# A change to a kernel

A Trainium2 kernel in raw Bass. Each change is traced through the code before it is run; then its result is given, and at the end why.

## The inputs

From the reference program:

~~~python
D_MODEL = 2048
BATCH = 1
SEQ = 256
DEPTH = 2
N_META = 16
CHUNK = 64
Q_BLOCK = 128
NORM_EPS = 1e-6
A_HEADS = 8
A_HEAD_DIM = 128
A_Q_RANK = 512
A_KV_RANK = 256
IDX_HEADS = 16
IDX_DIM = 64
TOPK_MAX = 256
TOPK_FRAC = 4
B_HEADS = 8
B_HEAD_DIM = 128
CONV_K = 4
C_HEADS = 8
C_QK_DIM = 256
C_V_DIM = 512
ROT_BASE = 10000.0
D_FF = -(-8 * D_MODEL // (3 * 256)) * 256
A_WIDTH = A_HEADS * A_HEAD_DIM
B_WIDTH = B_HEADS * B_HEAD_DIM
HY_IN_SIZES = (A_Q_RANK, A_KV_RANK, IDX_DIM, IDX_HEADS, 3 * B_WIDTH, B_WIDTH, B_HEADS, B_HEADS)
HY_IN_COLS = sum(HY_IN_SIZES)
C_QK_WIDTH = C_HEADS * C_QK_DIM
C_V_WIDTH = C_HEADS * C_V_DIM
RET_IN_SIZES = (C_QK_WIDTH, C_QK_WIDTH, C_V_WIDTH, C_V_WIDTH)
RET_IN_COLS = sum(RET_IN_SIZES)
N_EVEN = (DEPTH + 1) // 2
N_ODD = DEPTH // 2
kernel_name = 'hybrid_dsa_gdn_retention_trunk'
_drawn_inputs = setup_inputs
def setup_inputs(seed: int = 0) -> dict:
    key = jax.random.key(seed)
    keys = iter(jax.random.split(key, 32))
    f32 = jnp.float32
    def normal(shape, scale):
        return jax.random.normal(next(keys), shape, f32) * scale
    def gain(shape):
        return 1.0 + normal(shape, 0.02)
    ne, no = N_EVEN, N_ODD
    a_log = jnp.log(jax.random.uniform(next(keys), (ne, B_HEADS), f32, 1.0, 16.0))
    dt = jnp.exp(jax.random.uniform(next(keys), (ne, B_HEADS), f32,
                                    math.log(1e-3), math.log(1e-1)))
    return {
        'x': normal((BATCH, SEQ, D_MODEL), 1.0),
        'meta_tokens': normal((N_META, D_MODEL), 1.0),
        'mix_norm_pre': gain((DEPTH, D_MODEL)),
        'mix_norm_post': gain((DEPTH, D_MODEL)),
        'ffn_norm_pre': gain((DEPTH, D_MODEL)),
        'ffn_norm_post': gain((DEPTH, D_MODEL)),
        'hy_w_in': normal((ne, D_MODEL, HY_IN_COLS), D_MODEL ** -0.5),
        'dsa_q_norm': gain((ne, A_Q_RANK)),
        'dsa_w_uq': normal((ne, A_Q_RANK, A_WIDTH), A_Q_RANK ** -0.5),
        'dsa_w_qidx': normal((ne, A_Q_RANK, IDX_HEADS * IDX_DIM), A_Q_RANK ** -0.5),
        'dsa_kv_norm': gain((ne, A_KV_RANK)),
        'dsa_w_ukv': normal((ne, A_KV_RANK, 2 * A_WIDTH), A_KV_RANK ** -0.5),
        'dsa_kidx_norm': gain((ne, IDX_DIM)),
        'gdn_conv_w': normal((ne, CONV_K, 3 * B_WIDTH), CONV_K ** -0.5),
        'gdn_a_log': a_log,
        'gdn_dt_bias': dt + jnp.log(-jnp.expm1(-dt)),
        'gdn_o_norm': gain((ne, B_HEAD_DIM)),
        'hy_w_out': normal((ne, A_WIDTH + B_WIDTH, D_MODEL), (A_WIDTH + B_WIDTH) ** -0.5),
        'ret_w_in': normal((no, D_MODEL, RET_IN_COLS), D_MODEL ** -0.5),
        'ret_w_out': normal((no, C_V_WIDTH, D_MODEL), C_V_WIDTH ** -0.5),
        'ffn_w_gate': normal((DEPTH, D_MODEL, D_FF), D_MODEL ** -0.5),
        'ffn_w_up': normal((DEPTH, D_MODEL, D_FF), D_MODEL ** -0.5),
        'ffn_w_down': normal((DEPTH, D_FF, D_MODEL), D_FF ** -0.5),
    }
def setup_inputs(seed=0):
    import zlib
    import numpy as np
    out = dict(_drawn_inputs(seed))
    spreads = {}
    factors = {'ffn_norm_post': 2.968, 'dsa_kv_norm': 4.69, 'gdn_o_norm': 8.0}
    for name, (base, spread) in spreads.items():
        noise = np.random.default_rng([zlib.crc32(name.encode()), seed]).standard_normal(out[name].shape)
        drawn = base * np.exp(spread * noise) if base else spread * noise
        out[name] = jnp.asarray(drawn.astype(out[name].dtype))
    for name, factor in factors.items():
        out[name] = (out[name] * factor).astype(out[name].dtype)
    return out
~~~

## The kernel

This version passes the check below. Parts that the changes do not touch are left out, as marked.

~~~python
from contextlib import ExitStack
import numpy as np
import concourse.bass as bass
from concourse import mybir
F32 = mybir.dt.float32
F32R = mybir.dt.float32r
ACT = mybir.ActivationFunctionType
ALU = mybir.AluOpType
AX = mybir.AxisListType
P = 128
D = 2048
META = 16
SEQ = 256
T = META + SEQ
KC = D // P
DFF = 5632
HEADS = 8
EPS = 1e-6
BLK = [(0, 128), (128, 128), (256, 16)]
ROW = [(0, 128), (128, 256), (384, 272)]
ROWS_W = 656
TOPK = 64
IDX_HEADS = 16
IDX_DIM = 64
CH = 91
NCH = 3
# ... lines 27 to 32 left out
MASKED = -1.0e30
NONCAUSAL = -3.0e38
TAKEN = -3.4e38
TAKEN_EDGE = -3.3e38
def stage_table():
    table, at = {}, [0, 0, 0]
# ... lines 39 to 47 left out
        at = [x + y for x, y in zip(at, sizes)]
    return table
LAG = 3
INDEX_Q = (12, 24, 12)
def head_at(i):
# ... lines 53 to 58 stand in the diff
    return 6 * a + 22, 11 * a + 48, 6 * a + 28, 3 * a + 11
EARLY_K = [0, 1, 2, 3, 4, 8, 9, 10, 11, 12, 13, 14]
LATE_K = [5, 6, 7, 15]
# ... lines 62 to 80 left out
class Steps:
    def __init__(self, sem, names):
        self.sem, self.names = sem, names.split()
    def after(self, name, rnd=0):
        return rnd * len(self.names) + (self.names.index(name) + 1)
def trunk(nc, a, out):
    ctx = ExitStack()
    st = stage_table()
    with ctx:
        def sb(name, shape, dt=F32, c=ctx):
            return c.enter_context(nc.sbuf_tensor(name, shape, dt))
        def sem(name):
            return ctx.enter_context(nc.semaphore(name))
# ... lines 94 to 104 left out
        ident = sb("ident", [P, P])
# ... lines 106 to 113 left out
        with ExitStack() as early:
            q_index = sb("q_index", [P, 8, T], F32, early)
        with ExitStack() as first:
# ... lines 117 to 119 left out
            cq_lo = sb("cq_lo", [P, 4, T], F32R, first)
            ckv_hi = sb("ckv_hi", [P, 2, 3 * P], F32R, first)
            ckv_lo = sb("ckv_lo", [P, 2, 3 * P], F32R, first)
# ... lines 123 to 129 stand in the diff
            gb8 = sb("gb8", [HEADS, 2, LP], F32, first)
            gsel = sb("gsel", [HEADS, 2, LP], F32, first)
            decay8 = sb("decay8", [HEADS, 4], F32, first)
# ... lines 133 to 136 left out
            gate = sb("gate", [P, T], F32, first)
            kq = sb("kq", [P, 4, LP], F32, first)
            dec = sb("dec", [P, LP], F32, first)
            state = sb("state", [P, P], F32, first)
# ... lines 141 to 146 left out
            v_h = sb("v_h", [P, 3, P], F32, first)
            dsa_s = sb("dsa_s", [P, ROWS_W], F32, first)
            p_t = sb("p_t", [P, 432], F32, first)
# ... lines 150 to 161 left out
        def carve(cursor, shape):
            n = int(np.prod(shape[1:]))
            part = flat[0:shape[0], cursor[0]:cursor[0] + n]
# ... lines 165 to 170 stand in the diff
        at = carve(c2, [CH, NCH, CH])
        at_l = carve(c2, [CH, NCH, CH])
        qk = carve(c2, [CH, NCH, CH])
# ... lines 174 to 192 left out
        ps = ctx.enter_context(nc.psum_tensor("ps", [P, 8, 512], F32))
        BK_SUM, BK_D0, BK_D1, BK_0, BK_1, BK_2, BK_3 = 2, 2, 3, 4, 5, 6, 7
# ... lines 195 to 197 left out
        const_in = sem("const_in")
# ... lines 199 to 204 left out
        drained = sem("drained")
# ... lines 206 to 216 left out
        mid_ready = sem("mid_ready")
        mid_hi_ready = sem("mid_hi_ready")
        mid_lo_ready = sem("mid_lo_ready")
# ... lines 220 to 230 stand in the diff
        CV = Steps(sem("conv_dve"), "t00 t01 t02 t03 t10 t11 t12 t13 t20 t21 t22 t23")
        CA = Steps(sem("conv_act"), "silu0 silu1 silu2 gate")
        DP = Steps(sem("dsa_pe"), "logits turned attended")
        DV = Steps(sem("dsa_dve"), "scored maxed recips y_lo")
        DA = Steps(sem("dsa_act"), "values exped probs turned y_hi")
        GP = Steps(sem("gdn_pe"), "sums spread scores turned tm0 "
                   + " ".join(f"y{i} z{i} zt{i}" for i in range(1, LEVELS - 1))
                   + f" y{LEVELS - 1} zt{LEVELS - 1} w v0 k0 v1 k1 v2 o2")
        GA = Steps(sem("gdn_act"), "squared ln rnorm decayed decmat tm0 "
                   + " ".join(f"y{i}" for i in range(1, LEVELS)) + " w vn0 vn1 vn2")
        GV = Steps(sem("gdn_dve"), "select kq kb arg masked mats at0 tt0 rows "
                   + " ".join(f"tm{i} tt{i}" for i in range(1, LEVELS - 1)) + f" tt{LEVELS - 1} s0 s1")
        GG = Steps(sem("gdn_pool"), " ".join(f"lev{i}" for i in range(1, LEVELS)))
        FP = Steps(sem("gate_pe"), "osum")
        FA = Steps(sem("gate_act"), "o ln rnorm y_hi")
        FV = Steps(sem("gate_dve"), "om0 om1 y_lo")
        RP = Steps(sem("ret_pe"), "vt0 vt1 vt2 vt3 scores o osum")
        RV = Steps(sem("ret_dve"), "s s2 recip gr y y_lo")
        RA = Steps(sem("ret_act"), "dmask vr0 vr1 vr2 vr3 g0 g1 osq g2 rooted g3 y_hi")
        RG = Steps(sem("ret_pool"), "q k pair sum")
# ... lines 251 to 269 left out
        def _(sp):
            sp.dma_start(gains[:], a["gains"]).then_inc(gains_in, 16)
            sp.dma_start(raw[:, 0], a["w_latent"][0]).then_inc(piece_in[0], 16)
            for i in range(4):
                sp.dma_start(h[:, 4 * i:4 * i + 4, :], a["x_t"][:, 4 * i:4 * i + 4, :]).then_inc(h_in[i], 16)
                if i == 0:
                    sp.dma_start(ones[:], a["ones"]).then_inc(ones_in, 16)
                if i == 1:
                    sp.dma_start(raw[:, 1], a["w_latent"][1]).then_inc(piece_in[1], 16)
            sp.dma_start(ident[:], a["ident"]).then_inc(const_in, 16)
            sp.dma_start(lat_gain[:, :], a["lat_gain"]).then_inc(const_in, 16)
            sp.dma_start(levels[:], a["levels"]).then_inc(const_in, 16)
# ... lines 282 to 287 stand in the diff
            base = st["latent"][0]
            with sp.Fori(1, 4) as i:
                for s in range(2):
                    load(s, FULL, a["w_latent"][ds1(2 * i + s)], base + 2 * i + s)
# ... lines 292 to 311 left out
            def ffn(layer):
                for half in range(2):
                    n = 2 * layer + half
                    base = st[f"up{n}"][0]
# ... lines 316 to 318 left out
                    base = st[f"down{n}"][0]
# ... lines 320 to 323 left out
            sp.wait_ge(products, st["up0"][1])
            sp.dma_start(rope[:], a["rope"]).then_inc(const1_in, 16)
            sp.dma_start(lg[:], a["log_gamma"]).then_inc(const1_in, 16)
            base = st["ret_in"][0]
            with sp.Fori(0, 6 * HEADS) as i:
                for s in range(2):
                    load(s, FULL, a["w_ret_in"][ds1(2 * i + s)], base + 2 * i + s)
            base = st["ret_out"][0]
            with sp.Fori(0, KC) as i:
                for s in range(2):
                    load(s, FULL, a["w_ret_out"][ds1(2 * i + s)], base + 2 * i + s)
            ffn(1)
            for k0, k1 in ((0, 4), (4, 8), (8, 12), (12, 14), (14, 16)):
# ... lines 337 to 343 stand in the diff
            return [(0, P), (T - P, P), (P, T - 2 * P)] if FROM[norm] == 0 else [(META, P), (T - P, P)]
        def square_slot(norm, k):
# ... lines 346 to 348 left out
        def _(pe):
            def mm(o, lhs, rhs, start, stop):
                return nc.tensor.matmul(o, lhs, rhs, start=start, stop=stop)
            def multiply(o, slot, w0, n, xh, xl, start=True, stop=True, before=None, behind=None, piece=None):
# ... lines 353 to 367 left out
            def open_tile(piece, tile):
                pe.wait_ge(lo_ready, 2 * piece + 1)
                if not (isinstance(tile, int) and tile < 2):
                    pe.wait_ge(drained, tile - 1)
            def sum_of(norm, k):
# ... lines 373 to 377 left out
                mm(ps[:, BK_SUM, t0:T], ones[:], square_slot(norm, k), first,
                   isinstance(k, int) and k == KC - 1).then_inc(summed, 1)
# ... lines 380 to 411 left out
            def fresh_pair(base, tile0, norm, t0):
                behind = 1 if norm else 10
                pe.wait_ge(lo_ready, 2 * base + 1)
                for k in range(KC + behind):
# ... lines 416 to 424 left out
                    if norm == 0 and k < KC:
                        half = fresh_lo(norm, k, t0)
# ... lines 427 to 434 left out
                    if norm and k < KC:
                        half = fresh_lo(norm, k, t0)
# ... lines 437 to 439 left out
            def from_x(stage, n_pairs, norm=None, t0=0):
                base, _, tile0 = st[stage]
# ... lines 442 to 459 left out
                with pe.Fori(start, n_pairs) as i:
                    for s in range(2):
                        open_tile(base + 2 * i + s, tile0 + 2 * i + s)
                        multiply(ps[:, s, t0:T], s, 0, KC, xh, xl, piece=base + 2 * i + s).then_inc(products, 1)
            def out_proj(stage, n_sub, n_chunks, width, src_hi, src_lo, t0, norm, ready):
                base, _, tile0 = st[stage]
                def tile(i, s, fresh):
                    for sub in range(n_sub):
                        slot = (n_sub * s + sub) % 2
                        if sub == 0:
                            open_tile(base + n_sub * (2 * i + s), tile0 + 2 * i + s)
                        else:
                            pe.wait_ge(lo_ready, 2 * (base + n_sub * (2 * i + s) + sub) + 1)
                        multiply(ps[:, s, t0:T], slot, 0, n_chunks,
# ... lines 474 to 476 left out
                                 piece=base + n_sub * (2 * i + s) + sub).then_inc(products, 1)
# ... lines 478 to 489 left out
            pe.wait_ge(const_in, CONSTS0)
            pe.wait_ge(cleared, 1)
            def part(i, s, k0, k1):
# ... lines 493 to 495 left out
                last = multiply(ps[:, s % 2, 0:T], s % 2, k0, k1 - k0, lambda k: x_hi[:, k0 + k],
                                lambda k: x_lo[:, k0 + k], k0 == 0, k1 == KC, piece=piece + s)
# ... lines 498 to 514 stand in the diff
                multiply(ps[:, 0, 0:T], 0, 0, 4, lambda k: cq_hi[:, k], lambda k: cq_lo[:, k]).then_inc(products, 1)
            def dsa_kv(i):
                piece, _, tile, _ = dsa_at(i)
# ... lines 518 to 520 left out
                for b in range(3):
                    o = ps[:, BK_D0, b * P:(b + 1) * P]
# ... lines 523 to 529 left out
            def dsa_logits(i):
                pe.wait_ge(drained, dsa_at(i)[2] + 2)
                pe.wait_ge(DA.sem, DA.after("values", i))
                for b, (q0, n) in enumerate(BLK):
                    keys = ROW[b][1]
# ... lines 535 to 725 left out
            pe.wait_ge(LA.sem, LA.after("squared"))
            for k in range(4):
                mm(ps[:, BK_D1, 0:T], ones[:], q_index[:, k], k == 0, k == 3)
# ... lines 729 to 739 stand in the diff
            pe.wait_ge(LV.sem, LV.after("lo"))
            for t in range(8):
                open_tile(INDEX_Q[0] + t // 4, INDEX_Q[2] + t)
                if t % 4 == 2:
                    pe.wait_ge(lo_ready, 2 * (INDEX_Q[0] + t // 4) + 2)
                multiply(ps[:, t % 2, 0:T], t // 4, 4 * (t % 4), 4, lambda k: cq_hi[:, k], lambda k: cq_lo[:, k]
                         ).then_inc(products, 1)
            pe.wait_ge(drained, INDEX_Q[2] + 8)
            def columns():
                pe.wait_ge(LV.sem, LV.after("scan2"))
                for w in range(2):
                    for n in range(NCH):
                        c0 = (w * NCH + n) * HEADS
                        last = nc.tensor.transpose(ps[0:CH, BK_2, c0:c0 + HEADS], gb8[:, w, n * CH:(n + 1) * CH],
                                                   ident[0:HEADS, 0:HEADS])
# ... lines 755 to 761 stand in the diff
                piece, _, tile, _ = LAST_AT[f"mix{n}"]
                if k0 == 0:
                    open_tile(piece, tile)
# ... lines 765 to 868 left out
            base, _, tile0 = st["ret_in"]
# ... lines 870 to 928 left out
        def _(act):
# ... lines 930 to 939 left out
            def split_next(stage, i, q, per_round, width, parts=(0, 1)):
                base, sig, _ = st[stage]
# ... lines 942 to 1065 left out
            act.wait_ge(const_in, CONSTS0)
            act.wait_ge(drained, 8)
            nc.scalar.activation(q_index[:, 0:7], lat[:, 0:7], ACT.Square).then_inc(LA.sem, 1)
            act.wait_ge(LP_.sem, LP_.after("summed"))
            for r, (bank, width) in enumerate(((BK_D1, 4 * P), (BK_0, 2 * P), (BK_1, P))):
                last = nc.scalar.activation(kq[:, 1 + r, 0:T], ps[:, bank, 0:T], ACT.Sqrt, scale=1.0 / width,
                                            bias=eps_col[:, 0:1])
            last.then_inc(LA.sem, 1)
            split_head(0, 2)
            act.wait_ge(LV.sem, LV.after("norm_q"))
            nc.scalar.activation(cq_hi[:], lat[:, 0:4], ACT.Copy).then_inc(LA.sem, 1)
            act.wait_ge(LV.sem, LV.after("norm_kv"))
            nc.scalar.activation(ckv_hi[:, :, 0:T], lat[:, 4:6], ACT.Copy).then_inc(LA.sem, 1)
            split_head(0, 3)
            split_head(0, 4)
            def take_index(t):
                act.wait_ge(products, INDEX_Q[1] + t + 1)
                act.wait_ge(drained, INDEX_Q[2] + t)
                nc.scalar.activation(q_index[:, t], ps[:, t % 2, 0:T], ACT.Copy).then_inc(drained, 1)
            act.wait_ge(LV.sem, LV.after("shifted"))
# ... lines 1086 to 1088 left out
            split_hi(INDEX_Q[0] // 2 + 1, FULL, 1, INDEX_Q[1] - 1)
            act.wait_ge(LV.sem, LV.after("abs"))
# ... lines 1091 to 1093 left out
            split_hi(INDEX_Q[0] // 2 + 2, FULL, 0, INDEX_Q[1] + 2, 2)
            act.wait_ge(LA.sem, LA.after("exp"))
            nc.scalar.activation(gsel[:, 1, 0:T], gsel[:, 1, 0:T], ACT.Ln, bias=eps_col[0:HEADS, 1:2]).then_inc(LA.sem, 1)
            take_index(4)
            take_index(5)
            nc.scalar.activation(decay8[:, 2:3], decay8[:, 0:1], ACT.Exp).then_inc(LA.sem, 1)
# ... lines 1100 to 1116 stand in the diff
                    if s < 2:
                        act.wait_ge(GV.sem, GV.after("kq", g))
                    else:
                        act.wait_ge(GP.sem, GP.after("turned", g))
                nc.scalar.activation(qkv[:, s, 0:T], conv_acc[:, s], ACT.Silu).then_inc(CA.sem, 1)
            def gate_of(i, f):
                act.wait_ge(drained, head_at(i)[2] + 4)
                if f is not None:
                    act.wait_ge(FV.sem, FV.after("om1", f))
                nc.scalar.activation(gate[:], r_post[:], ACT.Silu).then_inc(CA.sem, 1)
# ... lines 1127 to 1130 left out
            def dsa_exp(i):
                act.wait_ge(DV.sem, DV.after("maxed", i))
                for b, (q0, n) in enumerate(BLK):
                    c0, keys = ROW[b]
                    last = nc.scalar.activation(dsa_s[0:n, c0:c0 + keys], dsa_s[0:n, c0:c0 + keys], ACT.Exp,
                                                bias=mx[0:n, b:b + 1], accum_out=rs[0:n, b:b + 1])
                last.then_inc(DA.sem, 1)
            def dsa_probs(i):
                act.wait_ge(DV.sem, DV.after("recips", i))
                for b, (q0, n) in enumerate(BLK):
                    c0, keys = ROW[b]
# ... lines 1142 to 1144 left out
            def dsa_turned(i):
                act.wait_ge(DP.sem, DP.after("turned", i))
                nc.scalar.activation(p_t[:, 0:416], ps[:, BK_D0, 0:416], ACT.Copy)
                nc.scalar.activation(p_t[0:16, 416:432], ps[0:16, BK_D0, 416:432], ACT.Copy).then_inc(DA.sem, 1)
            def dsa_y(i):
                act.wait_ge(DP.sem, DP.after("attended", i))
                apart()
                nc.scalar.activation(y_hi[:, ds1(i), :], ps[:, BK_D1, 0:T], ACT.Copy).then_inc(DA.sem, 1)
# ... lines 1153 to 1155 left out
                act.wait_ge(GP.sem, GP.after("sums", i))
# ... lines 1157 to 1412 left out
            base, _, tile0 = st["ret_in"]
# ... lines 1414 to 1420 left out
            def ret_round(i, last):
# ... lines 1422 to 1430 left out
                for s in range(12):
# ... lines 1432 to 1453 left out
                    if s == 11:
                        silu_g(2)
                        act.wait_ge(RP.sem, RP.after("osum", i))
                        nc.scalar.activation(ret_r[:], ps[:, BK_2, 0:SEQ], ACT.Sqrt, scale=1.0 / (4 * P),
                                             bias=eps_col[:, 0:1]).then_inc(RA.sem, 1)
# ... lines 1459 to 1467 left out
        def _(dve):
# ... lines 1469 to 1575 left out
            def take_tile(i, s):
# ... lines 1577 to 1579 left out
                if s < 3:
                    V.tensor_tensor(conv_in[:, s, 3:3 + T], ps[:, s % 2, 0:T], r_pre[:], ALU.mult
                                    ).then_inc(drained, 1)
                else:
                    if not first:
                        dve.wait_ge(CA.sem, CA.after("gate", i - 1))
                    V.tensor_tensor(r_post[:], ps[:, s % 2, 0:T], r_pre[:], ALU.mult).then_inc(drained, 1)
            def conv(i, s, taps):
                for k in taps:
                    if k == 0:
                        dve.wait_ge(drained, head_at(i)[2] + s + 1)
                        if not (isinstance(i, int) and i == 0):
# ... lines 1592 to 1594 left out
                    else:
                        dve.wait_ge(CV.sem, CV.after(f"t{s}{k - 1}", i))
                        V.scalar_tensor_tensor(conv_acc[:, s], conv_in[:, s, k:k + T], conv_w[:, ds1(i), s, k:k + 1],
# ... lines 1598 to 1603 stand in the diff
            split_lo_part(0, 2, range(4))
            dve.wait_ge(LV.sem, LV.after("recip"))
            for k in range(4):
                last = V.scalar_tensor_tensor(lat[:, k], lat[:, k], lat_gain[:, k:k + 1], kq[:, 1, 0:T],
                                              ALU.mult, ALU.mult)
            last.then_inc(LV.sem, 1)
            V.scalar_tensor_tensor(kidx[:], lat[:, 6], lat_gain[:, 6:7], kq[:, 3, 0:T], ALU.mult, ALU.mult)
            for k in range(4, 6):
                last = V.scalar_tensor_tensor(lat[:, k], lat[:, k], lat_gain[:, k:k + 1], kq[:, 2, 0:T],
                                              ALU.mult, ALU.mult)
            last.then_inc(LV.sem, 1)
            dve.wait_ge(LA.sem, LA.after("hi_kv"))
            V.tensor_tensor(cq_lo[:], lat[:, 0:4], cq_hi[:], ALU.subtract)
            V.tensor_tensor(ckv_lo[:, :, 0:T], lat[:, 4:6], ckv_hi[:, :, 0:T], ALU.subtract).then_inc(LV.sem, 1)
# ... lines 1618 to 1622 left out
            V.tensor_copy(gb8[:, 1, 0:T], lat[32:32 + HEADS, 7]).then_inc(LV.sem, 1)
            take_tile(0, 3)
            dve.wait_ge(LV.sem, LV.after("shifted"))
            V.tensor_scalar(gsel[:, 0, 0:T], gsel[:, 0, 0:T], decay8[:, 1:2], None, ALU.add).then_inc(LV.sem, 1)
            dve.wait_ge(LV.sem, LV.after("dt"))
            V.tensor_scalar(gb8[:, 0, 0:T], gsel[:, 0, 0:T], 0.0, None, ALU.max).then_inc(LV.sem, 1)
            V.scalar_tensor_tensor(gsel[:, 1, 0:T], gsel[:, 0, 0:T], -1.0, gsel[:, 0, 0:T], ALU.mult, ALU.min
                                   ).then_inc(LV.sem, 1)
# ... lines 1631 to 1633 left out
            V.tensor_scalar(gb8[:, 1, 0:T], gb8[:, 1, 0:T], 1.0, None, ALU.add).then_inc(LV.sem, 1)
            dve.wait_ge(LV.sem, LV.after("one"))
            V.reciprocal(gb8[:, 1, 0:T], gb8[:, 1, 0:T]).then_inc(LV.sem, 1)
# ... lines 1637 to 1639 left out
            V.tensor_tensor(gb8[:, 0, 0:T], gb8[:, 0, 0:T], gsel[:, 1, 0:T], ALU.add).then_inc(LV.sem, 1)
            dve.wait_ge(LA.sem, LA.after("a_exp"))
            V.tensor_scalar(decay8[:, 3:4], decay8[:, 2:3], -1.0, None, ALU.mult).then_inc(LV.sem, 1)
            dve.wait_ge(LV.sem, LV.after("nea"))
            V.tensor_scalar(gsel[:, 0, 0:T], gb8[:, 0, 0:T], decay8[:, 3:4], None, ALU.mult).then_inc(LV.sem, 1)
            dve.wait_ge(LV.sem, LV.after("decay"))
            for n in range(NCH):
                c = slice(n * CH, (n + 1) * CH)
                V.tensor_tensor_scan(gb8[:, 0, c], ones[0:HEADS, 0:CH], gsel[:, 0, c], 0.0, ALU.mult, ALU.add
# ... lines 1649 to 1692 stand in the diff
                dve.wait_ge(products, dsa_at(i)[1] + 1)
                V.tensor_copy(q_h, ps[:, 0, 0:T]).then_inc(drained, 1)
            def dsa_take_k(i):
                dve.wait_ge(products, dsa_at(i)[1] + 2)
                V.tensor_copy(k_h, ps[:, 1, 0:T]).then_inc(drained, 1)
            def dsa_score(i):
                dve.wait_ge(DP.sem, DP.after("logits", i))
                for b, (q0, n) in enumerate(BLK):
                    c0, keys = ROW[b]
                    src = ps[0:n, BK_D0, 128 * b:128 * b + keys] if b < 2 else ps[0:n, BK_D1, 0:keys]
# ... lines 1703 to 1705 left out
                dve.wait_ge(DV.sem, DV.after("scored", i))
                for b, (q0, n) in enumerate(BLK):
                    c0, keys = ROW[b]
# ... lines 1709 to 1722 left out
            def bank(b):
# ... lines 1724 to 1726 left out
            def gdn_select(i):
                V.tensor_scalar(gsel[:], gb8[:], ident[0:HEADS, ds1(i)], None, ALU.mult).then_inc(GV.sem, 1)
# ... lines 1729 to 1760 left out
                dve.wait_ge(GV.sem, GV.after("at0", i))
# ... lines 1762 to 1778 left out
                dve.wait_ge(CA.sem, CA.after("gate", i))
# ... lines 1780 to 1798 left out
                        dve.wait_ge(LP_.sem, LP_.after("columns"))
# ... lines 1800 to 2008 left out
            base, sig, tile0 = st["ret_in"]
            def ret_finish(i):
                dve.wait_ge(RV.sem, RV.after("recip", i))
# ... lines 2012 to 2024 left out
            def ret_round(i):
                first = isinstance(i, int) and i == 0
                for s in range(12):
# ... lines 2028 to 2048 left out
                    elif s < 8:
                        if s > 4:
                            dve.wait_ge(RP.sem, RP.after(f"vt{s - 5}", i))
                        V.tensor_tensor(v_t, tile, r_pre[:], ALU.mult).then_inc(drained, 1)
                    else:
                        V.tensor_tensor(ret_g[:, s - 8], ps[:, s % 2, META:T], r_pre[:, META:T], ALU.mult
                                        ).then_inc(drained, 1)
# ... lines 2056 to 2077 left out
        def _(pool):
            G = nc.gpsimd
            G.memset(eps_col[:, 0:1], EPS)
            G.memset(eps_col[:, 1:2], 1.0)
            G.memset(scratch[:], 1.0)
            G.memset(ckv_hi[:, :, T:3 * P].bitcast(F32), 0.0)
            G.memset(ckv_lo[:, :, T:3 * P].bitcast(F32), 0.0)
            G.memset(conv_in[:, :, 0:3], 0.0)
            G.memset(qkv[:, :, T:LP], 0.0)
# ... lines 2087 to 2103 stand in the diff
                if l == 1:
                    pool.wait_ge(GV.sem, GV.after("tt0", i))
                else:
                    pool.wait_ge(GP.sem, GP.after(f"y{l - 1}", i))
# ... lines 2108 to 2125 stand in the diff
            def square_sum(norm):
                t0 = FROM[norm]
                def add(k, slot):
                    pool.wait_ge(squared, KC * norm + k + 1)
                    if isinstance(k, int) and k == 0:
                        G.tensor_copy(sq_sum[:, t0:T], sq[:, slot, t0:T]).then_inc(summed, 1)
                    else:
                        pool.wait_ge(summed, KC * norm + k)
                        G.tensor_tensor(sq_sum[:, t0:T], sq_sum[:, t0:T], sq[:, slot, t0:T], ALU.add
# ... lines 2135 to 2145 left out
            with pool.Fori(0, HEADS) as i:
                for s, (dst, t0) in enumerate(((q_rot, META), (k_rot, 0))):
                    pool.wait_ge(drained, tile0 + 12 * i + 2 * s + 2)
                    G.tensor_tensor(dst[:, 0], rot_a[:, 0, t0:T], dst[:, 0], ALU.subtract)
                    G.tensor_tensor(dst[:, 1], rot_a[:, 1, t0:T], dst[:, 1], ALU.add).then_inc(RG.sem, 1)
                pool.wait_ge(RA.sem, RA.after("osq", i))
                G.tensor_tensor(ret_sq[:, 0:2], ret_sq[:, 0:2], ret_sq[:, 2:4], ALU.add).then_inc(RG.sem, 1)
                pool.wait_ge(RG.sem, RG.after("pair", i))
                G.tensor_tensor(ret_sq[:, 0], ret_sq[:, 0], ret_sq[:, 1], ALU.add).then_inc(RG.sem, 1)
# ... lines 2155 to 2161 left out
def kernel(**inputs):
# ... lines 2163 to 2171 left out
    arrays = {
# ... lines 2173 to 2191 left out
    def pairs(m):
# ... lines 2193 to 2197 left out
    arrays["gains"] = np.stack([by_chunk(n) for n in norms], 1)
    kn = g["dsa_kidx_norm"][0]
    arrays["lat_gain"] = np.concatenate([by_chunk(g["dsa_q_norm"][0]), by_chunk(g["dsa_kv_norm"][0]),
                                         np.concatenate([kn, kn])[:, None], g["gdn_o_norm"][0][:, None]], 1)
    cw = g["gdn_conv_w"][0].reshape(4, 3, HEADS, P)
    arrays["conv_w"] = cw.transpose(3, 2, 1, 0)
    arrays["decay8"] = np.stack([g["gdn_a_log"][0], g["gdn_dt_bias"][0]], 1)
    arrays["ones"] = np.ones((P, P), np.float32)
    arrays["ident"] = np.eye(P, dtype=np.float32)
# ... lines 2207 to 2212 stand in the diff
    log_gamma = np.log(1.0 - 2.0 ** (-5.0 - np.arange(HEADS)))
    arrays["log_gamma"] = np.tile(log_gamma.astype(np.float32), (P, 1))
    rel = np.full((P, 416), 1.0e9, np.float32)
    for (c0, q0, nq), (k0, nk) in zip(RROW, BLK):
        dist = (META + q0 + np.arange(nq))[None, :] - (k0 + np.arange(nk))[:, None]
        rel[:nk, c0:c0 + nq] = np.where(dist >= 0, dist, 1.0e9)
    arrays["rel"] = rel
    arrays = {k: np.ascontiguousarray(v) for k, v in arrays.items()}
# ... lines 2221 to 2228 left out
~~~

## The check

Each version is built for the chip and then run in the instruction-level simulator with its race detector on. The run must end, and the outputs must be finite and agree with the reference within bounds. A version can fail by a data race, a semaphore race, a deadlock, NaN or inf, wrong values, a read of memory that it has not written, or a refusal by the build. The simulator fills memory that was never written with NaN and refuses most reads of bytes that still belong to an earlier tile.

## Change 1, to the kernel above

~~~diff
--- before.py
+++ after.py
@@ -53,6 +53,15 @@
     if isinstance(i, int) and i < LAG:
         return [(8, 16, 8, 4), (14, 32, 20, 7), (18, 40, 24, 9)][i]
     return 6 * i + 6, 11 * i + 18, 6 * i + 12, 3 * i + 3
+HALF0, LAST2, FOLD0, FOLD2, FULL1 = 0, 8, 10, 11, 12
+N_DOTS = FULL1 + IDX_HEADS
+INDEX_AT = {(1, s): (2 * s, 2 * s + 1) for s in range(6)}
+INDEX_AT.update({(1, s): (FULL1 + s - 6,) for s in range(6, 16)})
+INDEX_AT.update({(2, s): (FULL1 + 10 + 2 * s, FULL1 + 11 + 2 * s) for s in range(3)})
+TOP_AT = {(1, 8 + m): (0, m) for m in range(TOPK // 8)}
+TOP_AT.update({(2, 4 + m): (1, m) for m in range(TOPK // 8)})
+def scored_after(c):
+    return c + 1 if c < LAST2 else c - 3
 def dsa_at(a):
     if isinstance(a, int) and a > HEADS - LAG:
         return LAST_AT[f"dsa{a}"]
@@ -123,7 +132,10 @@
             kidx = sb("kidx", [P, T], F32, first)
             bias = sb("bias", [P, ROWS_W], F32, first)
             lat_gain = sb("lat_gain", [P, 8], F32, first)
-            widx = sb("widx", [P, 3, IDX_HEADS], F32, first)
+            widx = sb("widx", [P, IDX_HEADS], F32, first)
+            widx0 = sb("widx0", [P, IDX_HEADS // 2], F32, first)
+            fold = sb("fold", [P, 90], F32, first)
+            fold_w = sb("fold_w", [P, 2, 16], F32, first)
             levels = sb("levels", [CH, LEVELS, CH], F32, first)
             upto = sb("upto", [CH, CH], F32, first)
             conv_w = sb("conv_w", [P, HEADS, 3, 4], F32, first)
@@ -165,6 +177,8 @@
             cursor[0] += n
             assert cursor[0] <= KC * T
             return part if len(shape) == 2 else part.rearrange("p (x y) -> p x y", x=shape[1])
+        q_some = [gate[:, 0:2 * P], v_h[:, 1:3, :].rearrange("p c t -> p (c t)")]
+        q_last = state[:, :]
         c1 = [0]
         lat = carve(c1, [P, 8, T])
         c2 = [0]
@@ -220,11 +234,12 @@
         out_done = sem("out_done")
         LA = Steps(sem("lat_act"), "squared rooted hi_q hi_kv beta_exp exp ln a_exp decayed")
         LP_ = Steps(sem("lat_pe"), "summed index_w columns")
-        LV = Steps(sem("lat_dve"), "recip norm_q norm_kv lo shifted dt max abs one packed softplus nea decay "
+        LV = Steps(sem("lat_dve"), "pairs recip norm_q norm_kv lo shifted dt max abs one packed softplus nea decay "
                    "scan0 scan1 scan2 widx cols01 cols3")
         dots = sem("dots")
         relued = sem("relued")
         scored = sem("scored")
+        packed = sem("packed")
         TV = Steps(sem("top_dve"), " ".join(f"m{i} r{i}" for i in range(TOPK // 8)) + " chosen")
         causal = sem("causal")
         bias_done = sem("bias_done")
@@ -282,6 +297,7 @@
             sp.dma_start(upto[:], a["upto"]).then_inc(const_in, 16)
             sp.dma_start(conv_w[:], a["conv_w"]).then_inc(const_in, 16)
             sp.dma_start(decay8[:, 0:2], a["decay8"]).then_inc(const_in, 16)
+            sp.dma_start(fold[:], a["fold"]).then_inc(const_in, 16)
             def load(slot, width, src, piece):
                 sp.wait_ge(lo_ready, 2 * (piece - 1))
                 sp.dma_start(raw[:, slot, 0:width], src).then_inc(piece_in[slot], 16)
@@ -337,7 +353,7 @@
                 sp.wait_ge(h_ready, 3 * KC + k1)
                 sp.dma_start(out[:, k0:k1, :], h[:, k0:k1, META:T]).then_inc(out_done, 16)
             sp.wait_ge(out_done, 5 * 16)
-        CONSTS0 = 6 * 16
+        CONSTS0 = 7 * 16
         CONSTS1 = 2 * 16
         FROM = [0, 0, 0, 0, 0, META, META, META]
         def token_blocks(norm):
@@ -498,17 +514,34 @@
                 if k1 == KC:
                     last.then_inc(products, 1)
             def index_pair(i, slot):
-                if not isinstance(i, int) or i not in (1, 2) or (i == 2 and slot >= 8):
-                    return
-                for c in range(2 * slot, 2 * slot + 2):
-                    c += 2 * IDX_HEADS * (i - 1)
-                    b, n_head = divmod(c, IDX_HEADS)
-                    q0, n = BLK[b]
-                    half = IDX_DIM * (n_head % 2)
+                for c in INDEX_AT.get((i, slot), ()) if isinstance(i, int) else ():
                     if c >= 2:
                         pe.wait_ge(relued, c - 1)
-                    mm(ps[0:n, BK_D0 + c % 2, 0:ROW[b][1]], q_index[half:half + IDX_DIM, n_head // 2, q0:q0 + n],
-                       kidx[half:half + IDX_DIM, 0:ROW[b][1]], True, True).then_inc(dots, 1)
+                    bank = BK_D0 + c % 2
+                    if c < FOLD0:
+                        half = slice(IDX_DIM * (c % 2), IDX_DIM * (c % 2) + IDX_DIM)
+                        if c < LAST2:
+                            o, q, keys = ps[:, bank, 0:P], q_some[c // 4][half, c // 2 % 2 * P:c // 2 % 2 * P + P], P
+                            pe.wait_ge(packed, 4 * (c // 2) + 4)
+                        else:
+                            o, q, keys = ps[:, bank, 0:T], q_last[half, :], T
+                            pe.wait_ge(packed, 16)
+                        mm(o, q, kidx[half, 0:keys], True, True).then_inc(dots, 1)
+                    elif c == FOLD0:
+                        pe.wait_ge(scored, scored_after(LAST2 - 1))
+                        last = mm(ps[0:64, bank, 0:P], fold[:, 26:90], v_h[:, 0, :], True, True)
+                        last.then_inc(dots, 1)
+                    elif c == FOLD2:
+                        pe.wait_ge(LV.sem, LV.after("widx"))
+                        pe.wait_ge(relued, FOLD0)
+                        for q in range(2):
+                            last = mm(ps[0:16, bank, 0:T], fold_w[:, q, :], dsa_s[:, q * T:(q + 1) * T], q == 0, q == 1)
+                        last.then_inc(dots, 1)
+                    else:
+                        n_head = c - FULL1
+                        half = slice(IDX_DIM * (n_head % 2), IDX_DIM * (n_head % 2) + IDX_DIM)
+                        mm(ps[:, bank, 0:2 * P], q_index[half, n_head // 2, P:2 * P], kidx[half, 0:2 * P], True, True
+                           ).then_inc(dots, 1)
             def dsa_q(i):
                 piece, _, tile, _ = dsa_at(i)
                 open_tile(piece, tile)
@@ -729,11 +762,11 @@
             for k in range(2):
                 mm(ps[:, BK_0, 0:T], ones[:], q_index[:, 4 + k], k == 0, k == 1)
             mm(ps[:, BK_1, 0:T], ones[:], q_index[:, 6], True, True).then_inc(LP_.sem, 1)
-            for b, (q0, n) in enumerate(BLK):
-                last = nc.tensor.transpose(ps[0:n, BK_3, 16 * b:16 * b + 16], lat[0:16, 7, q0:q0 + n],
-                                           ident[0:16, 0:16])
-            last.then_inc(LP_.sem, 1)
             part(0, 0, 4, 16)
+            for b in range(2):
+                nc.tensor.transpose(ps[:, BK_3, 16 * b:16 * b + 16], lat[0:16, 7, b * P:(b + 1) * P], ident[0:16, 0:16])
+            pe.wait_ge(LV.sem, LV.after("pairs"))
+            mm(ps[:, BK_3, 32:34], v_h[0:16, 1, :], fold[0:16, 24:26], True, True).then_inc(LP_.sem, 1)
             part(0, 1, 0, 16)
             part(0, 2, 0, 16)
             part(0, 3, 0, 16)
@@ -755,7 +788,7 @@
                 last.then_inc(LP_.sem, 1)
             mixer_body(1, 0, None, None)
             mixer_body(2, 1, 0, None)
-            pe.wait_ge(relued, 3 * IDX_HEADS)
+            pe.wait_ge(relued, N_DOTS)
             with pe.Fori(0, HEADS - LAG) as i:
                 mixer_body(i + 3, i + 2, i + 1, i)
             def mix(n, k0, k1):
@@ -1100,17 +1133,19 @@
             take_index(6)
             take_index(7)
             def index_pair(i, slot):
-                if not isinstance(i, int) or i not in (1, 2) or (i == 2 and slot >= 8):
-                    return
-                for c in range(2 * slot, 2 * slot + 2):
-                    c += 2 * IDX_HEADS * (i - 1)
-                    b = c // IDX_HEADS
-                    n, keys, at0 = BLK[b][1], ROW[b][1], T * (c % 2)
+                for c in INDEX_AT.get((i, slot), ()) if isinstance(i, int) else ():
+                    bank, at0 = BK_D0 + c % 2, T * (c % 2)
                     act.wait_ge(dots, c + 1)
-                    if c >= 2:
-                        act.wait_ge(scored, c - 1)
-                    nc.scalar.activation(dsa_s[0:n, at0:at0 + keys], ps[0:n, BK_D0 + c % 2, 0:keys],
-                                         ACT.Relu).then_inc(relued, 1)
+                    if c == FOLD0:
+                        nc.scalar.activation(p_t[0:64, 0:P], ps[0:64, bank, 0:P], ACT.Copy).then_inc(relued, 1)
+                    elif c == FOLD2:
+                        nc.scalar.activation(p_t[64:80, 0:T], ps[0:16, bank, 0:T], ACT.Copy).then_inc(relued, 1)
+                    else:
+                        keys = P if c < LAST2 else T if c < FOLD0 else 2 * P
+                        if 2 <= c < FOLD0 or c >= FULL1 + 2:
+                            act.wait_ge(scored, scored_after(c - 2))
+                        nc.scalar.activation(dsa_s[:, at0:at0 + keys], ps[:, bank, 0:keys], ACT.Relu
+                                             ).then_inc(relued, 1)
             def silu(i, s, g):
                 act.wait_ge(CV.sem, CV.after(f"t{s}3", i))
                 if g is not None:
@@ -1598,6 +1633,10 @@
                                                conv_acc[:, s], ALU.mult, ALU.add).then_inc(CV.sem, 1)
             split_lo_part(0, 1, range(4))
             dve.wait_ge(const_in, CONSTS0)
+            dve.wait_ge(drained, 8)
+            V.tensor_tensor(v_h[0:16, 1, :].rearrange("p (m q) -> p m q", m=8),
+                            lat[0:16, 7, 2 * P:T].unsqueeze(1).to_broadcast([16, 8, 16]),
+                            fold[0:16, 16:24].unsqueeze(2).to_broadcast([16, 8, 16]), ALU.mult).then_inc(LV.sem, 1)
             dve.wait_ge(LA.sem, LA.after("rooted"))
             V.reciprocal(kq[:, 1:4, 0:T], kq[:, 1:4, 0:T]).then_inc(LV.sem, 1)
             take_tile(0, 0)
@@ -1649,44 +1688,50 @@
                                      ).then_inc(LV.sem, 1)
             dve.wait_ge(LP_.sem, LP_.after("index_w"))
             w_scale = (IDX_HEADS * IDX_DIM) ** -0.5
-            V.tensor_scalar(widx[:, 0:2], ps[:, BK_3, 0:32].rearrange("p (b t) -> p b t", b=2), w_scale, None,
-                            ALU.mult)
-            V.tensor_scalar(widx[0:16, 2], ps[0:16, BK_3, 32:48], w_scale, None, ALU.mult).then_inc(LV.sem, 1)
+            for q in range(2):
+                V.tensor_scalar(widx0[64 * q:64 * q + 64, :].rearrange("p (m e) -> p m e", e=2),
+                                ps[64:P, BK_3, 0:16].rearrange("p (m t e) -> p m t e", t=2, e=2)[:, :, q, :], w_scale,
+                                None, ALU.mult)
+            V.tensor_scalar(widx[:], ps[:, BK_3, 16:32], w_scale, None, ALU.mult)
+            V.tensor_tensor(fold_w[:], fold[:, 0:16].unsqueeze(1).to_broadcast([P, 2, 16]),
+                            ps[:, BK_3, 32:34].unsqueeze(2).to_broadcast([P, 2, 16]), ALU.mult).then_inc(LV.sem, 1)
             conv(0, 2, range(4))
             dve.wait_ge(LV.sem, LV.after("scan2"))
             def index_pair(i, slot):
-                if not isinstance(i, int) or i not in (1, 2):
+                if not isinstance(i, int):
                     return
-                for c in range(2 * slot, 2 * slot + 2):
-                    if i == 2 and slot >= 8:
-                        break
-                    c += 2 * IDX_HEADS * (i - 1)
-                    b, n_head = divmod(c, IDX_HEADS)
-                    n, (c0, keys) = BLK[b][1], ROW[b]
-                    acc = bias[0:n, c0:c0 + keys]
+                for c in INDEX_AT.get((i, slot), ()):
+                    if LAST2 <= c < FULL1:
+                        continue
                     dve.wait_ge(relued, c + 1)
-                    one, w = dsa_s[0:n, T * (c % 2):T * (c % 2) + keys], widx[0:n, b, n_head:n_head + 1]
-                    if n_head == 0:
+                    keys = P if c < LAST2 else 2 * P
+                    one = dsa_s[:, T * (c % 2):T * (c % 2) + keys]
+                    acc, w = (v_h[:, 0, :], widx0[:, c:c + 1]) if c < LAST2 else (
+                        bias[:, P:3 * P], widx[:, c - FULL1:c - FULL1 + 1])
+                    if c in (0, FULL1):
                         V.tensor_scalar(acc, one, w, None, ALU.mult).then_inc(scored, 1)
                     else:
-                        dve.wait_ge(scored, c)
+                        dve.wait_ge(scored, scored_after(c - 1))
                         V.scalar_tensor_tensor(acc, one, w, acc, ALU.mult, ALU.add).then_inc(scored, 1)
-                b = 2 * (i - 1) + slot // 8 - 1
-                m = slot % 8
-                if b < 0:
+                if (i, slot) not in TOP_AT:
                     return
-                n, (c0, keys) = BLK[b][1], ROW[b]
-                acc = bias[0:n, c0:c0 + keys]
+                rnd, m = TOP_AT[i, slot]
+                n, acc = [(80, p_t[0:80, 0:T]), (P, bias[:, P:3 * P])][rnd]
                 if m == 0:
-                    dve.wait_ge(causal, b + 1)
+                    dve.wait_ge(causal, 2 + rnd)
                 else:
-                    dve.wait_ge(TV.sem, TV.after(f"r{m - 1}", b))
+                    dve.wait_ge(TV.sem, TV.after(f"r{m - 1}", rnd))
                 V.max(top8[0:n, :], acc).then_inc(TV.sem, 1)
-                dve.wait_ge(TV.sem, TV.after(f"m{m}", b))
+                dve.wait_ge(TV.sem, TV.after(f"m{m}", rnd))
                 V.match_replace(acc, top8[0:n, :], acc, TAKEN).then_inc(TV.sem, 1)
                 if m == TOPK // 8 - 1:
-                    dve.wait_ge(TV.sem, TV.after(f"r{m}", b))
-                    V.tensor_scalar(acc, acc, TAKEN_EDGE, MASKED, ALU.is_gt, ALU.mult).then_inc(TV.sem, 1)
+                    dve.wait_ge(TV.sem, TV.after(f"r{m}", rnd))
+                    if rnd == 0:
+                        V.tensor_scalar(bias[64:P, 0:P], p_t[0:64, 0:P], TAKEN_EDGE, MASKED, ALU.is_gt, ALU.mult)
+                        V.tensor_scalar(bias[0:16, 3 * P:ROWS_W], p_t[64:80, 0:T], TAKEN_EDGE, MASKED, ALU.is_gt,
+                                        ALU.mult).then_inc(TV.sem, 1)
+                    else:
+                        V.tensor_scalar(acc, acc, TAKEN_EDGE, MASKED, ALU.is_gt, ALU.mult).then_inc(TV.sem, 1)
             def dsa_lo(i, s, width):
                 split_lo(s % 2, width, dsa_at(i)[0] + s)
             def dsa_take_q(i):
@@ -2087,17 +2132,30 @@
             G.memset(kq[:, 0:2, T:LP], 0.0)
             G.memset(gb8[:, :, T:LP], 0.0)
             G.memset(conv_acc[:, 2, 0:P], 0.0)
+            G.memset(p_t[0:64, P:T], NONCAUSAL)
+            G.memset(bias[0:64, 0:P], 0.0)
             G.memset(gsel[:, :, T:LP], 0.0).then_inc(cleared, 1)
+            for t in range(8):
+                pool.wait_ge(drained, INDEX_Q[2] + t + 1)
+                G.tensor_copy(q_some[t // 4][:, 64 * (t % 4):64 * (t % 4) + 64], q_index[:, t, 64:P]).then_inc(packed, 1)
+                G.tensor_copy(q_last[:, 16 * t:16 * t + 16], q_index[:, t, 2 * P:T]).then_inc(packed, 1)
+            def hide_folded():
+                pool.wait_ge(relued, FOLD2 + 1)
+                G.affine_select(out=p_t[0:64, 0:P], in_=p_t[0:64, 0:P], pattern=[[-1, P]], compare_op=ALU.is_ge,
+                                fill=NONCAUSAL, base=64, channel_multiplier=1).then_inc(causal, 1)
+                pool.wait_ge(causal, 1)
+                G.affine_select(out=p_t[0:80, 0:T], in_=p_t[0:80, 0:T], pattern=[[-1, T]], compare_op=ALU.is_ge,
+                                fill=NONCAUSAL, base=2 * P - 64, channel_multiplier=1).then_inc(causal, 1)
             def hide_later(b):
                 q0, n = BLK[b]
                 acc = bias[0:n, ROW[b][0]:ROW[b][0] + ROW[b][1]]
-                pool.wait_ge(scored, IDX_HEADS * (b + 1))
+                pool.wait_ge(scored, scored_after(N_DOTS - 1))
                 G.affine_select(out=acc, in_=acc, pattern=[[-1, ROW[b][1]]], compare_op=ALU.is_ge, fill=NONCAUSAL,
                                 base=q0, channel_multiplier=1).then_inc(causal, 1)
             def finish_bias(b):
                 q0, n = BLK[b]
                 acc = bias[0:n, ROW[b][0]:ROW[b][0] + ROW[b][1]]
-                pool.wait_ge(TV.sem, TV.after("chosen", b))
+                pool.wait_ge(TV.sem, TV.after("chosen", b % 2))
                 G.affine_select(out=acc, in_=acc, pattern=[[-1, ROW[b][1]]], compare_op=ALU.is_ge, fill=MASKED,
                                 base=q0, channel_multiplier=1).then_inc(bias_done, 1)
             def level(i, l):
@@ -2108,18 +2166,15 @@
                 G.tensor_tensor(at_l, at, levels[:, l].unsqueeze(1).to_broadcast([CH, NCH, CH]), ALU.mult
                                 ).then_inc(GG.sem, 1)
             for l in range(1, LEVELS):
-                if l == 5:
-                    hide_later(0)
+                if l == 3:
+                    hide_folded()
                 level(0, l)
+            finish_bias(0)
+            finish_bias(2)
             hide_later(1)
             for l in range(1, LEVELS):
-                if l == 2:
-                    finish_bias(0)
-                if l == 5:
-                    hide_later(2)
-                    finish_bias(1)
                 level(1, l)
-            finish_bias(2)
+            finish_bias(1)
             with pool.Fori(2, HEADS) as i:
                 for l in range(1, LEVELS):
                     level(i, l)
@@ -2207,6 +2262,10 @@
     j, i = np.arange(CH)[:, None], np.arange(CH)[None, :]
     arrays["levels"] = np.stack([((i >> l) % 2 == 1) & ((j >> l) == (i >> l) - 1) for l in range(LEVELS)], 1).astype(np.float32)
     arrays["upto"] = (j <= i).astype(np.float32)
+    row, head = np.arange(P)[:, None], np.arange(P)[:, None]
+    arrays["fold"] = np.concatenate([(row % 16 == np.arange(16)) * (IDX_HEADS * IDX_DIM) ** -0.5,
+                                     head // 2 == np.arange(8), head % 2 == np.arange(2),
+                                     row % 64 == np.arange(64)], 1).astype(np.float32)
     inv = 1.0 / (np.float32(10000.0) ** np.linspace(0.0, 1.0, P, dtype=np.float32))
     ang = np.arange(T, dtype=np.float32)[None, :] * inv.astype(np.float32)[:, None]
     arrays["rope"] = np.stack([np.cos(ang), np.sin(ang)], 1).astype(np.float32)
~~~

### Trace

1. Hunks, in order.
- Constants: `LAST2`=8, `FOLD0`=10, `FOLD2`=11, `FULL1`=12, `N_DOTS`=28, tables `INDEX_AT` and `TOP_AT`, `scored_after`.
- SBUF: `widx` shrinks; `widx0`, `fold`, `fold_w` are new.
- Aliases: `q_some` over `gate[:,0:256]` and `v_h[:,1:3]`; `q_last` over `state`.
- `LV` gains the step "pairs"; new semaphore `packed`.
- SP: DMA of `fold` on `const_in`; `CONSTS0` becomes 7*16.
- PE `index_pair`: new matmuls into banks 2/3.
- PE: two transposes and one matmul into `BK_3`, moved behind `part(0,0,4,16)`.
- PE waits `relued >= 28`.
- ACT `index_pair`: Relu into `dsa_s`, copies into `p_t`.
- DVE: "pairs" write into `v_h[0:16,1]`; `widx0`, `widx`, `fold_w`; scoring; top-k in two rounds.
- Pool: memsets, 16 packing copies, `hide_folded`, reordered `finish_bias`.
- Host: array `fold`, 16+8+2+64 = 90 columns.

2. Counts. DMAs on `const_in`: ident, lat_gain, levels, upto, conv_w, decay8, fold = 7, so 112 is the full count. `dots` and `relued` rise once for each c in 0..27, total 28 = `N_DOTS`. `scored` rises for c 0..7 (values 1..8) and c 12..27 (9..24); `scored_after(12)`=9, `scored_after(27)`=24. These agree. "pairs" is the first `LV` increment among the printed DVE lines.

3. Slots. (1,0..5) give c 0..11, (1,6..15) give c 12..21, (2,0..2) give c 22..27. Round 0 of top-k runs at (1,8..15) and needs `causal >= 2`; round 1 at (2,4..11) needs `causal >= 3`, after c=27 at (2,2).

4. `v_h[:,1]` has two uses. DVE writes `v_h[0:16,1,:]`; PE reads it after `LV.after("pairs")`. Pool overwrites it at t=4 (`q_some[1]` columns 0:64) after `drained >= 12+4+1`. That count comes from `take_index(4)`, which waits on `products` from PE matmuls issued after the `BK_3` matmul; the Trainium skill (TensorE) states matmuls complete in program order. The overwrite follows the read. The DVE wait `drained >= 8` covers `lat[:,7]`, as ACT's same wait shows.

5. Packing waits. c=0,1 read `gate` columns 0:128, written at t=0,1; `packed` is then 4 = 4*(0)+4. c=2,3: columns 128:256, t=2,3, wait 8. c=4,5: `q_some[1]` columns 0:128, wait 12. c=6,7: wait 16. c=8,9 read all of `state`, wait 16. One engine increments `packed`, so the counts are unambiguous.

6. Does `gate` get overwritten early? `gate_of` writes `gate[:]` on ACT. The index reads of `gate` are c=0..3 at slots (1,0),(1,1). The placement of `gate_of(0)` is in lines left out. `state` and `v_h` likewise: `dsa_kv(0)` first appears in `mixer_body(i + 3, i + 2, i + 1, i)`, after bodies 1 and 2, while `state` is first used by gdn head 0, also later than slots (1,0..4) on the printed arguments; the exact lines are left out.

7. Values, block 0. Output row r of c: r<64 is t=2(c//2), token 64+r; r>=64 is t+1. Head = 2t + c%2. With c=2m+e and q=r//64, head = 4m+2q+e. `widx0` rows 64q.., column 2m+e reads PSUM rows 64:128, column 4m+2q+e. Match. `fold[:,26:90]` sums rows r and r+64. Tokens 0..63 have at most 64 causal keys, so all are chosen; `bias[0:64,0:P]`=0 then `finish_bias(0)` masks later keys.

8. Values, block 2. `q_last` column 16t+j; row r = 16t+j, head 2t+(c%2). The pairs tile: `v[p,m,j] = w[p,256+j]*(p//2==m)`; the matmul with `p%2==e` gives `out[16m+j,e] = w[2m+e,256+j]`. `fold_w[r,q,j']` = scale*(r%16==j')*w. Relu c=8 lands at `dsa_s[:,0:T]`, c=9 at `[T:2T]`, matching q. PE waits `relued >= 10` before reading both.

9. `dsa_s` reuse after FOLD2. ACT c=12 writes `dsa_s[:,0:256]` with `dots >= 13`, which follows the FOLD2 matmuls; the read is done. ACT c=8 waits `scored >= scored_after(6)`=7, c=9 waits 8: DVE reads of c=6,7 are finished. c=14 waits `scored_after(12)`=9. DVE c=13 waits `scored_after(12)`=9 for the accumulator.

10. Bank and row tiles. c and c+2 share a bank; PE waits `relued >= c-1`, so the earlier ACT read is finished. FOLD0 uses bank 2 after `relued >= 9`; FOLD2 bank 3 after `relued >= 10`; c=12 after 11; c=13 after 12. In `BK_3`, transposes and the K=16 matmul all start at partition 0, one row tile. That matmul's start flag clears bits only, and nothing accumulates there. DVE reads `BK_3` after "index_w".

11. `widx0` visibility. DVE writes `widx0` and `widx` without their own increment, then uses them as pointer scalars, `widx0` from c=0 and `widx` from c=12. The Trainium skill (VectorE) warns that a same-engine read after write needs a semaphore. Between them stand `conv(0,2,range(4))`, which waits on later `CV` increments of the same FIFO engine, so the writes are covered. `fold_w` reaches PE through `LV.after("widx")`.

12. `p_t`. Pool memsets `p_t[0:64,P:T]` first; ACT writes `[0:64,0:P]` and `[64:80,0:T]`, disjoint from it. `hide_folded` waits `relued >= 12`. The first select masks key k > 64+p. The second waits `causal >= 1`, which is a later Pool increment than the memset, and reads `[0:80,0:T]`, all written. With base 192, rows 64..79 keep k <= 256+j; rows 0..63 columns >=128 stay NONCAUSAL. Later, `dsa_turned(0)` overwrites `p_t`; it depends on logits scoring that needs `bias_done`, which follows "chosen" round 0.

13. Top-k output. Rows of tokens 64..127 have at least 65 causal keys, so no NONCAUSAL filler is taken. `bias[64:P,0:P]` comes from `p_t[0:64]`, `bias[0:16,384:656]` from `p_t[64:80]`; single-input ops with starts at 0 and 64, and the passing code already shows a shifted copy from `lat[32:40]`; a 64-partition shift from 0 to 64 stays on quadrant boundaries. `finish_bias(0)` and `(2)` wait "chosen" round 0; `finish_bias(1)` round 1.

14. `bias_done` order changes: increments are now blocks 0, 2, 1. A consumer waiting for 3 is safe; the wait on `bias_done` is in lines left out. The last increment now comes after all `level(1,l)`, the same place as the old `finish_bias(2)`.

15. Deadlock? Pool blocks at `hide_folded` before `level(0,3)` until c=11 at slot (1,5). `finish_bias(0)` needs slot (1,15), `hide_later(1)` needs (2,2), then `level(1,1)`. If PE or DVE needed `lev1` of head 1 before slot (2,2), or `lev3` of head 0 before (1,5), the run would stop. The old code held `level(0,5)` until (1,7) and `level(1,1)` until (1,15); the new bound on `level(1,1)` is three slots later. The slot positions against gdn steps are left out. The packing loop waits only on `drained`, whose producers do not need Pool beyond `cleared`.

16. Legality. `fold_w` has one PSUM input and a 4-byte SBUF output. The pairs op has both SBUF inputs starting at partition 0. Pool touches SBUF only. Added SBUF is about 0.4 KiB per partition; the total cannot be formed.

17. Weighing. Counts, layouts and printed waits agree; no certain fault shows. The riskiest new access is the Pool overwrite of `v_h[:,1]` against the PE read, closed by `pool.wait_ge(drained, INDEX_Q[2] + t + 1)`. Remaining risk lies in the aliases `gate` and `state` and the Pool ordering of step 15, which rest on unseen lines. The forecast is a pass.

Verdict before the run: it passes the check (chance of passing: 66 in 100).

### Result

The version passed the check. It also gave the right result on a Trainium2 chip.

## Why change 1 passed

A near version failed with a data race:

~~~text
PsumBankConflict: PSUM bank conflict (core 0): PE WRITE(ps) and the earlier PE WRITE(ps) both use PSUM bank 2, partitions 0-31, and nothing orders them: the earlier instruction is PE instruction #839 and engine PE is only synchronized with PE instructions through #826. PSUM collision: two Tensor Engine matmuls from different row tiles (stationary operands at SBUF partitions 0 and 64, tiling mode 64x64) write the same PSUM bank quadrant (partitions 0-63 and 0-63) without ordering. The PE array runs different row tiles of one tiling mode concurrently; on trn2 this is NRT error 1004 (PSUM_COLLISION) at 4 or more fp32 columns per matmul and silently wrong sums at 1-2 columns.
[cut]
~~~

From that version to this one:

~~~diff
--- before.py
+++ after.py
@@ -135,5 +135,5 @@
             widx = sb("widx", [P, IDX_HEADS], F32, first)
             widx0 = sb("widx0", [P, IDX_HEADS // 2], F32, first)
-            fold = sb("fold", [P, 26], F32, first)
+            fold = sb("fold", [P, 90], F32, first)
             fold_w = sb("fold_w", [P, 2, 16], F32, first)
             levels = sb("levels", [CH, LEVELS, CH], F32, first)
@@ -530,7 +530,5 @@
                     elif c == FOLD0:
                         pe.wait_ge(scored, scored_after(LAST2 - 1))
-                        for q in range(2):
-                            part64 = slice(64 * q, 64 * q + 64)
-                            last = mm(ps[0:64, bank, 0:P], ident[part64, part64], v_h[part64, 0, :], q == 0, q == 1)
+                        last = mm(ps[0:64, bank, 0:P], fold[:, 26:90], v_h[:, 0, :], True, True)
                         last.then_inc(dots, 1)
                     elif c == FOLD2:
@@ -2267,5 +2265,6 @@
     row, head = np.arange(P)[:, None], np.arange(P)[:, None]
     arrays["fold"] = np.concatenate([(row % 16 == np.arange(16)) * (IDX_HEADS * IDX_DIM) ** -0.5,
-                                     head // 2 == np.arange(8), head % 2 == np.arange(2)], 1).astype(np.float32)
+                                     head // 2 == np.arange(8), head % 2 == np.arange(2),
+                                     row % 64 == np.arange(64)], 1).astype(np.float32)
     inv = 1.0 / (np.float32(10000.0) ** np.linspace(0.0, 1.0, P, dtype=np.float32))
     ang = np.arange(T, dtype=np.float32)[None, :] * inv.astype(np.float32)[:, None]
~~~

The riskiest place is the fold at `c == FOLD0`, which adds rows r and r+64 of `v_h[:, 0, :]` into `ps[0:64, bank, 0:P]`, with bank `BK_D0 + 10 % 2` = 2.

The near version used two accumulating matmuls with stationary `ident[part64, part64]`, at SBUF partitions 0 and 64, both writing partitions 0-63 of bank 2 with no wait between them. The message gives no source line, but its bank, partitions and "tiling mode 64x64" fit this pair. It names #839 as the earlier write.

The rule comes from the message and from the Trainium skill page "PSUM — Partial Sum Buffer", which agree: different row tiles of one tiling mode must not write one bank quadrant together, and software must order them. Queue order alone does not.

This version issues one matmul, `mm(ps[0:64, bank, 0:P], fold[:, 26:90], v_h[:, 0, :], True, True)`, over all 128 partitions. The 64 added columns (16+8+2+64 = 90) hold `row % 64 == np.arange(64)`, so the array forms the sum.

The 64-row dot matmuls, also in the kernel before the change, stay safe because half and bank both follow parity: rows 0-63 write bank 2 and rows 64-127 write bank 3. Reuse of a bank waits `relued >= c - 1`. The near version on a chip: not run.

The trace in hindsight. The forecast was right. No step's conclusion is found false, but in step 4 "as ACT's same wait shows" is weak ground: the ACT read behind that wait is `lat[:, 0:7]`, which leaves out chunk 7. Steps 2, 5, 7–10 and 12 carried it, and their counts recount correctly. The trace missed the weakest place. Step 7 checked `fold[:,26:90]` only for values, step 10 tested row tiles only in `BK_3`, and step 17 ranked the `v_h[:,1]` overwrite as riskiest. Steps 6, 14 and 15 rested on left-out lines, and step 13 leaned on "the passing code already shows". The passing check settles the aliases of `gate`, `state` and `v_h`, the `bias_done` order, the Pool ordering and the partition-shifted writes for these runs.

To carry over. When a change adds matmuls whose stationary operands cover fewer than 128 partitions, list the start partition, bank and output partitions of each. Two of one tiling mode that start at different partitions and share a bank quadrant need an order between them (a wait or an explicit drain), or a change that removes the pair, such as separate banks or a single matmul over all partitions.
